# A change to a kernel

A Trainium2 kernel in raw Bass. Each change is traced through the code before it is run; then its result is given, and at the end why.

## The inputs

From the reference program:

~~~python
D_MODEL = 1024
BATCH = 1
SEQ = 256
DEPTH = 2
DEC_BATCH = 8
DEC_SEQ = 4
PAST_LEN = 2048
PAGE_SIZE = 128
RET_HEADS = 4
RET_DK = 64
RET_DV = 128
ML_HEADS = 4
ML_DH = 128
CONV_W = 4
RW_HEADS = 8
RW_DH = 64
RW_LORA_W = 64
RW_LORA_A = 64
RW_LORA_G = 128
RET_W = RET_HEADS * RET_DV
ML_W = ML_HEADS * ML_DH
RW_W = RW_HEADS * RW_DH
BRANCH_W = RET_W
N_BRANCH = 3
RW_COLS = 3 * RW_W + RW_LORA_W + RW_LORA_A + RW_LORA_G
IN_SPLITS = (RET_HEADS * RET_DK, RET_HEADS * RET_DK, RET_W, RET_W,
             ML_W, ML_W, ML_HEADS, ML_HEADS, ML_W,
             RW_COLS, N_BRANCH * D_MODEL)
RW_SPLITS = (RW_W, RW_W, RW_W, RW_LORA_W, RW_LORA_A, RW_LORA_G)
N_IN = sum(IN_SPLITS)
D_FF = 2816
N_EXPERTS = 8
TOP_K = 2
D_FF_EXPERT = 1408
N_DENSE = (DEPTH + 1) // 2
N_MOE = DEPTH // 2
CHUNK = 128
NORM_EPS = 1e-6
GN_EPS = 1e-5
RW_GN_EPS = 64e-5
ROPE_BASE = 10000.0
RW_DECAY_SCALE = 0.606531
kernel_name = 'hybrid_retention_mlstm_rwkv7_moe_step'
~~~

The reference program's inputs, by name, type and shape:

~~~text
x_prompt: float32 [1, 256, 1024]
x_sample: float32 [8, 4, 1024]
state_ret: float32 [2, 8, 4, 64, 128]
state_mlstm_C: float32 [2, 8, 4, 128, 128]
state_mlstm_n: float32 [2, 8, 4, 128]
state_mlstm_m: float32 [2, 8, 4]
state_mlstm_conv: float32 [2, 8, 3, 512]
state_rwkv: float32 [2, 8, 8, 64, 64]
state_rwkv_shift: float32 [2, 8, 1792]
norm_mix: float32 [2, 1024]
w_in: float32 [2, 1024, 7944]
ret_gn: float32 [2, 512]
ml_conv_w: float32 [2, 4, 512]
ml_conv_b: float32 [2, 512]
ml_wq: float32 [2, 4, 128, 128]
ml_wk: float32 [2, 4, 128, 128]
ml_bi: float32 [2, 4]
ml_bf: float32 [2, 4]
ml_gn: float32 [2, 512]
ml_skip: float32 [2, 512]
rw_mu: float32 [2, 1792]
rw_w0: float32 [2, 512]
rw_w2: float32 [2, 64, 512]
rw_a0: float32 [2, 512]
rw_a2: float32 [2, 64, 512]
rw_g2: float32 [2, 128, 512]
rw_kk: float32 [2, 512]
rw_ka: float32 [2, 512]
rw_rk: float32 [2, 512]
rw_gn_w: float32 [2, 512]
rw_gn_b: float32 [2, 512]
w_branch: float32 [2, 3, 512, 1024]
w_out: float32 [2, 1024, 1024]
norm_ffn: float32 [2, 1024]
ffn_w_gate: float32 [1, 1024, 2816]
ffn_w_up: float32 [1, 1024, 2816]
ffn_w_down: float32 [1, 2816, 1024]
moe_router: float32 [1, 1024, 8]
moe_w_gate: float32 [1, 8, 1024, 1408]
moe_w_up: float32 [1, 8, 1024, 1408]
moe_w_down: float32 [1, 8, 1408, 1024]
final_norm: float32 [1024]
~~~

## The kernel

This version passes the check below. Parts that the changes do not touch are left out, as marked.

~~~python
from contextlib import ExitStack
import concourse.bass as bass
import numpy as np
from concourse import mybir
F32 = mybir.dt.float32
ACT = mybir.ActivationFunctionType
ALU = mybir.AluOpType
AX_X = mybir.AxisListType.X
P = 128
DEPTH = 2
D = 1024
KT = D // P
# ... lines 13 to 51 left out
NJOIN = sum(LEVEL_GROUPS)
# ... lines 53 to 158 left out
def most_extra_passes():
    best = {0: 0}
    for rank, width in enumerate(WIDTHS):
        for spent, passes in list(best.items()):
            for extra, tokens in enumerate(range(width + 1, most_tokens(rank) + 1, LOOPW), 1):
# ... lines 164 to 167 left out
assert all(most_tokens(r) <= w + OVERS * LOOPW for r, w in enumerate(WIDTHS))
# ... lines 169 to 195 left out
    def __init__(self, sem, per_layer=1):
        self.sem, self.per = sem, per_layer
    def __call__(self, layer, k=1):
        return self.sem, layer * self.per + k
class Part:
    def __init__(self, whole, offset):
        self.sem, self.whole, self.offset = whole.sem, whole, offset
    def __call__(self, layer, k=1):
        return self.whole(layer, self.offset + k)
class Turns:
    def __init__(self):
        self.turn, self.used = 0, [0] * RING
    def take(self):
        s = self.turn % RING
        n = self.used[s]
        self.turn, self.used[s] = self.turn + 1, n + 1
        return s, n
    def pass_over(self, n):
        for _ in range(n):
            self.take()
    def last_use(self, s):
        return self.used[s]
    def loop(self, i, turns):
        inner = Turns()
        inner.turn = self.turn
        per = [0] * RING
        for k in range(turns):
            per[(self.turn + k) % RING] += 1
        inner.used = [self.used[s] + i * per[s] for s in range(RING)]
        return inner
    def after(self, passes, turns):
        for k in range(turns):
            self.used[(self.turn + k) % RING] += passes
        self.turn += passes * turns
HALF = T // 2
# ... lines 231 to 238 stand in the diff
FIRST_SLOT = [0 if u % 3 == 0 else 2 * (u % 3) for u in range(ND)]
FIRST_SLOT[-2:] = [2, 0]
ENDED = [0]
for _kind, _ in DENSE:
    ENDED.append(ENDED[-1] + (1 if _kind == "gu" else 2))
def before_in_slots(u):
    return max((v for v in range(u) if FIRST_SLOT[v] == FIRST_SLOT[u]), default=None)
def loads_into(u):
    n = 0
    for v in range(u + 1):
        if FIRST_SLOT[v] == FIRST_SLOT[u]:
            n += 2 if DENSE[v][0] == "down" and DENSE[v][1][0] == 1 else 1
    return n
def dense_loads(n):
    return loads_into(max(v for v in range(ND) if FIRST_SLOT[v] == n // 2 * 2))
def hidden_chunk(i):
    return 2 * i // 8
TOKENS_AT = [0] + [1 + DENSE.index(("gu", _end // 2 - 1)) for _, _end in CHUNKS]
def slab_spent(u, side):
    return STEP_AT[(1, 2) if DENSE[u][0] == "gu" and side == 0 else (1 if DENSE[u][0] == "gu" else side, 4)]
GROUPS = ([("mx", j) for j in range(4)] + [("mif", 0)] + [("mv", j) for j in range(5)] +
          [("rq", j) for j in range(2)] + [("rk", j) for j in range(2)] + [("rv", j) for j in range(5)] +
          [("mo", j) for j in range(4)] + [("rg", j) for j in range(4)] + [("zrw", j) for j in range(ZT)])
NG = len(GROUPS)
# ... lines 263 to 273 left out
assert sum(n for _, n in PLACES) == PRODUCTS * NEARLY_DONE, sum(n for _, n in PLACES)
def units_at(place, product):
    first = 0
# ... lines 277 to 281 left out
def through(kind):
    return 1 + max(n for n, g in enumerate(GROUPS) if g[0] == kind)
# ... lines 284 to 289 left out
NPROJ = sum(not piece_of(*g)[2] for g in GROUPS)
def seq4(ap):
    return ap.rearrange("p (b t) -> p b t", t=ST)
def build(nc, a, o):
    with ExitStack() as ctx:
        def sb(name, shape):
            return ctx.enter_context(nc.sbuf_tensor(name, shape, F32))
        def sig(name, per_layer=1):
            return Signal(ctx.enter_context(nc.semaphore(name)), per_layer)
# ... lines 299 to 301 left out
        ring = sb("ring", [P, RING, SLOT])
# ... lines 303 to 394 left out
        PL = at(25662, NP4, 4 + SB)
# ... lines 396 to 423 left out
        def dense_blocks(u, side):
            if DENSE[u][0] == "gu":
                o = SLOT // 2 * side
                return [dense_slot(u, m)[:, o + 512 * k:o + 512 * k + 512] for m in range(2) for k in range(2)]
            w = P * pairs_of(u)
            return [dense_slot(u, side)[:, w * n:w * n + w] for n in range(4)]
        def pairs_of(u):
            if DENSE[u][0] == "gu":
                return KT // 2
            first, end = CHUNKS[DENSE[u][1][0]]
            return (end - first) // 2
        def weight_sum(u, side, n):
            return WSUM[u % 2][side][:, n - 1, 0:P * pairs_of(u)]
        def part_rows(u, side):
            return PARTS[u % 2][:, 2 * side:2 * side + 2, :]
        def moving(u):
            if DENSE[u][0] == "gu":
                return xn, XT
            c = DENSE[u][1][0]
# ... lines 443 to 470 left out
        assert D + MB // TB * T <= LW["router"]
        pick_two = xn[:, 0:MB // TB, :]
        chosen = y_ret
        pcon = small(NPC)
        lg, top, gt, eq, cum, ex, pos, slot, sel1, sel2 = (small(3, NE) for _ in range(10))
        over = [small(3, NE) for _ in range(OVERS)]
        few, total, own = small(3), small(3), small(3)
        cnt, key, rank, place, width, blocks, upto, before, first, jump = (small(NE) for _ in range(10))
        beats, where = small(NE, NE), small(NE, NE)
        limit, more = small(OVERS, NE), small(OVERS, NE)
        order = small(PLAN_N)
        ended, begun = small(MAXEXTRA, NE), small(MAXEXTRA, NE)
        parts, q = small(4, 3, NE), small(4, 3)
        plan = ctx.enter_context(nc.sbuf_tensor("plan", [1, PLAN_N], mybir.dt.int32))
        def PCON(name, w, rows=P, off=0):
            return pcon[0:rows, PC[name] + off:PC[name] + off + w]
        slot_ld = [sig(f"slot_loaded{s}") for s in range(RING)]
        slot_fr = [sig(f"slab_used{s}") for s in range(RING)]
        ld_head, ld_con, ld_x, ld_lw, ld_hist = sig("ld_head"), sig("ld_con"), sig("ld_x"), sig("ld_lw"), sig("ld_hist")
        ld_c0, ld_n0, ld_ret, ld_rw = sig("ld_c0"), sig("ld_n0"), sig("ld_ret"), sig("ld_rw")
        st_ml, st_small, st_ret, st_rw, st_rws, st_y = (sig("st_ml"), sig("st_small"), sig("st_ret"), sig("st_rw"),
                                                             sig("st_rw_sample"), sig("st_y"))
        dch, ach = sig("vector_chain"), sig("scalar_chain")
        nm_sq, nm_sqv, nm_root, nm_xn = sig("nm_squares_scalar"), sig("nm_squares_vector"), sig("nm_root"), sig("nm_xn", 8)
# ... lines 495 to 502 stand in the diff
        ml_col, ml_colv = sig("ml_col"), sig("ml_colv")
        mqk_p, mqk_e, kdec_ok = sig("mqk_p", 11), sig("mqk_e", 11), sig("kdec_ok")
        ml_bc, ml_wl, ml_ex, ml_pw = sig("ml_bc", 4), sig("ml_wl", 4), sig("ml_ex", 4), sig("ml_pw", 4)
        ml_s = sig("ml_scores", 4)
        ml_nd, ml_ad, ml_h = sig("ml_nd", 4), sig("ml_ad", 4), sig("ml_h", 4)
        ml_cp, ml_cpe, ml_sc, ml_sca = sig("ml_cp"), sig("ml_cpe"), sig("ml_sc", 2), sig("ml_sca", 2)
        ml_zero, ml_samples, ml_sample_v = sig("ml_zero"), sig("ml_samples", 3), sig("ml_samples_vector", 3)
# ... lines 510 to 516 stand in the diff
            return hn_tensor.sem, 2 * q + 1
        def hn_spread(q):
            return hn_tensor.sem, 2 * q + 2
        r_tensor, r_vector, r_scalar = sig("retention_tensor", 12), sig("retention_vector", 8), sig("retention_scalar", 7)
        r_sw, r_kt, r_os, r_ot, r_sp, r_ss = (Part(r_tensor, k) for k in (0, 4, 7, 8, 9, 10))
        r_qr, r_ktd, r_pw = (Part(r_vector, k) for k in (0, 1, 4))
        r_sc, r_o, r_ssa = sig("r_sc", 4), sig("r_o", 4), sig("r_ssa", 2)
        r_oe, r_ose, r_ote, r_spe = (Part(r_scalar, k) for k in (0, 4, 5, 6))
        w_tensor, w_scalar, w_vector = sig("rwkv_tensor", 34), sig("rwkv_scalar", 23), sig("rwkv_vector", 24)
        w_lora, w_ss, w_bo, w_vt, w_g1, w_g2 = (Part(w_tensor, k) for k in (0, 12, 14, 16, 21, 31))
        w_thl, w_lorae, w_ssq, w_boe, w_E, w_vte = (Part(w_scalar, k) for k in (0, 1, 13, 14, 15, 18))
        w_zs, w_sq, w_kr, w_rk, w_kd, w_bd, w_F, w_pre, w_g1e, w_g2e, w_x0, w_km, w_umv = (Part(w_vector, k) for k in
                                                                          (0, 1, 2, 3, 4, 5, 6, 7, 8, 18, 21, 22, 23))
        w_zuv, rw_y, w_ob = sig("w_zero", 4), sig("rw_y"), sig("w_ob", 6)
        w_y, w_ye, w_p, w_pe = sig("w_y", NJOIN), sig("w_ye", NJOIN), sig("w_p", NJOIN), sig("w_pe", NJOIN)
        w_am0, w_am, w_xt = sig("w_first_mask"), sig("w_level_mask", len(LEVELS) - 1), sig("w_transposed", NJOIN)
        def join(m, g):
            return sum(LEVEL_GROUPS[:m]) + g + 1
        w_bt, w_bte = sig("w_bt", 5), sig("w_bte", 5)
        w_r, w_rn, w_u, w_ue, w_s, w_su = (sig("w_r", 5), sig("w_rn", 5), sig("w_u", 5), sig("w_ue", 5),
                                           sig("w_s", 4), sig("w_su", 4))
        w_oe = sig("w_oe", 6)
        w_bk, w_uma = sig("w_decayed_b", 2), sig("w_masked_scalar")
        w_st, w_sta = sig("w_st", 8), sig("w_sta", 8)
# ... lines 541 to 546 stand in the diff
        def part_copied(u, side, n):
            silus = sum(DENSE[v][0] == "gu" for v in range(u + (n == 4 and side == 1)))
            return d_copy.sem, 8 * u + 2 * (n - 1) + side + 1 + silus
# ... lines 550 to 556 stand in the diff
            return d_add.sem, 6 * u + 2 * n + side + 1
        def dense_loaded(u, side):
            return e_ld[FIRST_SLOT[u] + side].sem, 16 * loads_into(u)
        def expert_loads(k):
            return 16 * dense_loads(k) if k < 6 else 0
        def dense_x(k):
            return d_end.sem, ENDED[ND - 2] + k // 2 + 1
        rt_p, rt_v = sig("route_tensor", 4), sig("route_vector", 7)
        rt_part, rt_lg, rt_pos, rt_ct = (Part(rt_p, k) for k in range(4))
        rt_lp, rt_e, rt_sel, plan_ok, rt_q, rt_cr, extra_ok = (Part(rt_v, k) for k in range(7))
        rt_zero = sig("route_zero")
        rt_ex, rt_bc, rt_cha, rt_chd = sig("rt_ex"), sig("rt_bc"), sig("chosen_scalar"), sig("chosen_vector")
        xt_p, xt_a, xt_d = sig("xt_p"), sig("xt_a"), sig("xt_d")
        picked, in_ok, out_ok = sig("pick_chain"), sig("pick_in_ok"), sig("pick_out_ok")
        ga_p, ga_a, ga_d = sig("gather_p"), sig("gather_a"), sig("gather_d")
        e_ld = [sig(f"expert_slab_loaded{s}") for s in range(ETURNS)]
        e_used, e_gate, e_silu, e_hid = sig("expert_slab_used"), sig("expert_gate"), sig("expert_silu"), sig("expert_hidden")
        yg_a, yg_d = sig("yg_a"), sig("yg_d")
        sc_p, sc_e = sig("scatter_p"), sig("scatter_e")
        TOK = ((0, P), (P, P), (TP, TS))
        def vector_squares(n):
            if n == 3:
                return (0, KT - 1)
            return tuple(range(0, KT // 2) if n == 0 else range(KT - 1, KT))
        def square_done(n, k):
            mine = vector_squares(n)
            if k in mine:
                return nm_sqv.sem, sum(len(vector_squares(i)) + 1 for i in range(n)) + mine.index(k) + 1
            others = [i for i in range(KT) if i not in mine]
            return nm_sq.sem, sum(KT - len(vector_squares(i)) for i in range(n)) + others.index(k) + 1
        def rstd_done(n):
            return nm_sqv.sem, sum(len(vector_squares(i)) + 1 for i in range(n + 1))
        def norm_bank(n):
            return 0 if n == 3 else 4
        def sum_bank(n):
            return (3, 0, 3, 5, 4)[n]
        block = ctx.enter_context(nc.Block())
        @block.sync
        def _(sp):
            turns = Turns()
            def load(turns, src, width):
                s, n = turns.take()
                if not isinstance(n, int) or n > 0:
                    sp.wait_ge(slot_fr[s].sem, n)
                sp.dma_start(ring[:, s, 0:width], src).then_inc(slot_ld[s].sem, 16)
            def dense_load(u):
                kind, which = DENSE[u]
# ... lines 604 to 610 stand in the diff
                        sp.wait_ge(slot_fr[s].sem, turns.last_use(s))
                    to = dense_slot(u, side)
                    if kind == "gu":
                        sp.dma_start(to, a["gu"][2 * which + side]).then_inc(e_ld[n].sem, 16)
                        continue
                    (first, end), d = CHUNKS[which[0]], 4 * which[1] + 2 * side
                    to = to[:, 0:2 * P * (end - first)].rearrange("p (d n) -> p d n", d=2)
                    for e in range(2):
                        f0, f1 = max(first, FT * e), min(end, FT * e + FT)
                        if f0 < f1:
                            src = a["down"][KT * e + d:KT * e + d + 2, :, P * (f0 - FT * e):P * (f1 - FT * e)]
                            sp.dma_start(to[:, :, P * (f0 - first):P * (f1 - first)], src.rearrange("d p n -> p d n"))\
                                .then_inc(e_ld[n].sem, 16)
            sp.dma_start(X[:, 0:KT // 2, :], a["x"][:, 0:KT // 2, :]).then_inc(ld_head.sem, 16)
            sp.dma_start(X[:, KT // 2:, :], a["x"][:, KT // 2:, :]).then_inc(ld_x.sem, 16)
            for l in range(DEPTH):
                if l > 0:
                    sp.wait_ge(*x_mix(l - 1, 8))
                    sp.wait_ge(*nm_xn(2 * l - 1, KT))
# ... lines 630 to 635 stand in the diff
                        sp.dma_start(lw[:, :], a["lw"][l]).then_inc(ld_lw.sem, 16)
                    if l == 0 and k == RING - 1:
                        sp.dma_start(gate_bias[:, :], a["bias"]).then_inc(ld_con.sem, 16)
                        sp.dma_start(m0[:, :, :], a["m0"]).then_inc(ld_con.sem, 16)
                        sp.dma_start(con[:, CON_HEAD:], a["con"][:, CON_HEAD:]).then_inc(ld_con.sem, 16)
                rounds = len(UNITS) // 4 - 1
                with sp.Fori(0, rounds) as j:
                    inner = turns.loop(j, 4)
                    for k in range(4):
                        slab = a["mix"][l, bass.ds(j * 4 + (len(EARLY) + k), 1), :, 0:12 * P]
                        load(inner, slab.rearrange("a p n -> p (a n)"), 12 * P)
                turns.after(rounds, 4)
                def first_expert(slabs):
                    for k in slabs:
                        src = a["egu"][k] if k < FT else a["edown"][k - FT, :, 0:D * len(DOWN[k - FT])]
                        sp.dma_start(eslab(k), src).then_inc(e_ld[k].sem, 16)
                sp.wait_ge(*w_sta(l, 8))
                for q in range(2):
                    r = slice(CH * q, CH * q + CH)
                    sp.dma_start(o["rw_s"][l, r, :, :, CH * q:CH * q + CH], S0_rw[r]).then_inc(st_rws.sem, 16)
                if l > 0:
                    sp.wait_ge(*rw_y(l))
                    sp.wait_ge(st_rw.sem, 32 * (l + 1))
                    sp.wait_ge(st_rws.sem, 32 * (l + 1))
                    sp.dma_start(pcon, a["pcon"]).then_inc(ld_con.sem, 16)
# ... lines 661 to 664 left out
                if l == 0:
                    sp.wait_ge(*rw_y(l))
# ... lines 667 to 671 left out
                if l == 0:
                    for u in range(1, ND):
                        dense_load(u)
                    continue
                def expert(p, e):
                    for k in range(ETURNS):
                        sp.wait_ge(e_used.sem, p * ETURNS + (k + 1 - ETURNS))
                        if isinstance(p, int):
                            j = (k - IN_FLIGHT) % ETURNS
                            sp.wait_ge(e_ld[j].sem, p * 16 + (16 if k >= IN_FLIGHT else 0) + expert_loads(j))
# ... lines 682 to 686 left out
                        sp.dma_start(eslab(k)[:, 0:width], src.rearrange("a p n -> p (a n)")).then_inc(e_ld[k].sem, 16)
                for _ in range(RING):
                    s, n = turns.take()
                    sp.wait_ge(slot_fr[s].sem, n)
                    first_expert([s])
                sp.wait_ge(*nm_ms(2 * l + 1))
                first_expert([*range(RING, FREE), ETURNS - 1])
                sp.wait_ge(*plan_ok(0))
                for p in range(1, FIXED):
                    expert(p, sp.value_load(plan[0:1, p:p + 1], min_val=0, max_val=NE - 1))
                sp.wait_ge(*extra_ok(0))
                npass = sp.value_load(plan[0:1, PLAN_N - 1:PLAN_N], min_val=1, max_val=1 + MAXEXTRA)
                with sp.Fori(0, npass) as i:
                    expert(i + FIXED, sp.value_load(plan[0:1, bass.ds(i + FIXED, 1)], min_val=0, max_val=NE - 1))
            for k, n in ((0, 4), (4, 2), (6, 1), (7, 1)):
                sp.wait_ge(*nm_xn(2 * DEPTH, k + n))
                sp.dma_start(o["y"][:, k:k + n, :], xn[:, k:k + n, :]).then_inc(st_y.sem, 16)
            sp.wait_ge(st_y.sem, 64)
        @block.tensor
        def _(pe):
# ... lines 707 to 731 left out
            def groups(l, first, end):
                for n in range(first, end):
# ... lines 734 to 737 left out
                    if kind == "mif":
                        pe.wait_ge(*if_beside(l))
# ... lines 740 to 742 left out
                        last.then_inc(if_part.sem, 1)
# ... lines 744 to 750 left out
                    for k in range(KT):
                        if n == AFTER_IF and k == 4:
                            pe.wait_ge(ld_con.sem, 48)
                            pe.wait_ge(*if_copy(l))
# ... lines 755 to 806 left out
            def mlstm_qk(l):
                pe.wait_ge(*xc_ok(l))
# ... lines 809 to 830 left out
            def sample_scores(l):
                for h in range(NH):
                    for v, src in enumerate((rows[0:NH, 0, TP:T], rows[0:NH, 3, TP:T], arow[0:NH, :], rows[0:NH, 2, TP:T])):
# ... lines 834 to 882 left out
            def mlstm_state(l):
# ... lines 884 to 896 left out
                for g in range(2):
                    pe.wait_ge(*(ml_sca(l) if g else ml_cpe(l)))
                    if not g:
                        pe.wait_ge(*ml_out(l))
# ... lines 901 to 1156 left out
            def rwkv_sample_state(l, g):
                pe.wait_ge(*(w_umv, w_uma)[g](l))
                for j in range(NP4):
# ... lines 1160 to 1163 left out
                    if g == 1:
                        pe.wait_ge(*w_sta(l, j + 1))
# ... lines 1166 to 1209 left out
            def closing(l):
                pe.wait_ge(*u_sig(l, NEARLY_DONE))
                pe.wait_ge(*w_sta(l, 8))
                base = 24 * l + NEARLY_DONE
                with pe.Fori(0, 2) as i:
# ... lines 1215 to 1222 left out
                    pe.wait_ge(*rw_y(l))
# ... lines 1224 to 1239 left out
            def route():
# ... lines 1241 to 1247 left out
                for k in vector_squares(3):
                    pe.wait_ge(*square_done(3, k))
                    for i, (c0, m) in enumerate(TOK):
# ... lines 1251 to 1253 left out
                def token_tiles(first, end):
                    for n in range(first, end):
# ... lines 1256 to 1263 left out
                for i, (c0, m) in enumerate(TOK):
# ... lines 1265 to 1275 left out
            def choices():
                pe.wait_ge(*rt_q(0))
                for i, (c0, m) in enumerate(TOK):
                    last = pe.transpose(ps[0:4, 6, c0:c0 + m], q[0:m, :, i], C("ident", m, m))
                last.then_inc(rt_ct.sem, 1)
            def broadcast_choices():
                pe.wait_ge(*rt_cr(0))
                for v, bank in enumerate((7, 4, 5, 6)):
# ... lines 1284 to 1346 left out
            def down(p, blocks):
                for k, tiles in enumerate(DOWN):
                    slab_ = loaded(p, FT + k)
                    for t, f in enumerate(tiles):
# ... lines 1351 to 1375 left out
            def feed_forward():
                tok = 0
                for u, (kind, which) in enumerate(DENSE):
                    first_of = kind == "gu" and which == 0 or kind == "down" and which[1] == 0
                    for side, product in STEPS:
                        a11, a12, a21, a22 = dense_blocks(u, side)
                        whole, sums = moving(u)
                        n, low, high = pairs_of(u), slice(0, HALF), slice(HALF, T)
                        if product == 1:
                            if u > 0:
                                pe.wait_ge(*part_copied(u - 1, side, 4))
                            for m in range(2):
                                if kind == "gu" or m == side:
                                    pe.wait_ge(*dense_loaded(u, m))
                            if kind == "down" and first_of and side == 0:
                                pe.wait_ge(d_end.sem, ENDED[1 + max(v for v in range(u) if DENSE[v][0] == "gu" and
                                                                    hidden_chunk(DENSE[v][1]) == which[0])])
# ... lines 1393 to 1398 left out
                        if product in (6, 5, 7, 3):
                            pe.wait_ge(*weights_summed(u, side, {6: 2, 5: 1, 7: 3, 3: 4}[product]))
# ... lines 1401 to 1404 left out
                        for k in range(n):
# ... lines 1406 to 1408 left out
                            left, right = {
                                1: (a11[:, c], whole[:, k, low]),
                                2: (a12[:, c], whole[:, n + k, low]),
                                3: (weight_sum(u, side, 4)[:, c], whole[:, n + k, high]),
                                4: (a22[:, c], sums[:, 3, k, :]),
                                5: (weight_sum(u, side, 1)[:, c], sums[:, 0, k, :]),
                                6: (weight_sum(u, side, 2)[:, c], sums[:, 1, k, :]),
                                7: (weight_sum(u, side, 3)[:, c], sums[:, 2, k, :]),
# ... lines 1417 to 1421 left out
                pe.wait_ge(*part_copied(ND - 1, 1, 4))
                pe.wait_ge(*part_added(ND - 1, 1, 2))
            pe.wait_ge(ld_head.sem, 32)
            for l in range(DEPTH):
# ... lines 1426 to 1472 left out
                pe.wait_ge(*w_sta(l, 6))
# ... lines 1474 to 1487 left out
        def _(act):
# ... lines 1489 to 1495 left out
            def norm(n, npass=None):
                if n % 2 == 1:
                    act.wait_ge(st_rw.sem, 32 * (n // 2 + 1))
                    act.wait_ge(st_rws.sem, 32 * (n // 2 + 1))
# ... lines 1500 to 1526 left out
            def projections(l, first, end):
                for n in range(first, end):
# ... lines 1529 to 1533 left out
                    if kind == "mif":
                        act.wait_ge(*if_part(l))
                        A(rows[:, 2, :], ps[:, n % 4, 0:T], ACT.Copy).then_inc(if_copy.sem, 1)
                    if is_last:
                        act.wait_ge(slot_fr[current[1]].sem, current[2] + 1)
                    else:
                        act.wait_ge(*proj(l, sum(not piece_of(*g)[2] for g in GROUPS[:n + 1])))
# ... lines 1541 to 1627 left out
            def rwkv_prepare(l):
# ... lines 1629 to 1636 left out
                for j in range(4):
                    act.wait_ge(*w_lora(l, 2 * j + 2))
                    for q, (to, bias) in enumerate(((rw_lw, "w0"), (rw_a, "a0"))):
# ... lines 1640 to 1699 left out
            def unit_gates(l, place, first=0, end=None):
                for u in units_at(place, KT)[first:end]:
# ... lines 1702 to 1713 left out
            def feed_forward():
                for u, (kind, _) in enumerate(DENSE):
                    rows_ = [part_rows(u, side) for side in range(2)]
                    def copy(side, n):
                        act.wait_ge(*product_done(u, side, (1, 6, 7, 4)[n - 1]))
                        to = (rows_[side][:, 0, 0:HALF], rows_[side][:, 0, HALF:T], rows_[side][:, 1, HALF:T],
                              rows_[side][:, 1, 0:HALF])[n - 1]
                        A(to, ps[:, dense_bank(side, 1), 0:HALF], ACT.Silu if n == 4 and side == 0 and kind == "gu" else ACT.Copy)\
# ... lines 1722 to 1728 left out
                    if kind == "gu":
# ... lines 1730 to 1779 left out
            for l in range(DEPTH):
                norm(2 * l)
                projections(l, 0, AT_CONV)
                act.wait_ge(*conv_acc(l))
                A(xc, xc, ACT.Silu).then_inc(xc_ok.sem, 1)
# ... lines 1785 to 1812 left out
        def _(dve):
# ... lines 1814 to 1816 left out
            MUL, ADD, SUB, MAX, MIN = ALU.mult, ALU.add, ALU.subtract, ALU.max, ALU.min
# ... lines 1818 to 1823 left out
            def end(ap, n):
# ... lines 1825 to 1880 left out
            def conv(l):
                for j in range(4):
# ... lines 1883 to 1885 left out
                    if j == 1:
                        dve.wait_ge(ld_lw.sem, 16 * (l + 1))
                        w = lw[:, LW["if"]:LW["if"] + KT * IF].rearrange("p (k c) -> p k c", k=KT)
                        dve.tensor_copy(w[:, :, NH:2 * NH], w[:, :, TS:TS + NH]).then_inc(if_beside.sem, 1)
# ... lines 1890 to 1902 left out
                last.then_inc(conv_acc.sem, 1)
# ... lines 1904 to 1908 left out
                conv_out_ok(l)
            def conv_out_ok(l):
                dve.sem_inc(co_ok.sem, 1)
            def mlstm_gates(l):
# ... lines 1913 to 1925 left out
                m0b = end(m0[:, l, :], ST)
# ... lines 1927 to 1940 left out
            def mlstm_keys(l):
                dve.wait_ge(*mqk_e(l, 11))
                for i in range(2):
                    v = mkt[:, i, :].rearrange("p (h e) -> p h e", h=NH)
                    last = TT(v, v, end(gwc[:, 8 * i + 4:8 * i + 8], P), MUL)
# ... lines 1946 to 1948 left out
                TT(nqs.rearrange("p h (b t) -> p h b t", t=ST), q, end(n0.rearrange("p (b h) -> p h b", b=SB), ST), MUL)
                dve.wait_ge(*ml_zero(l))
                dve.tensor_copy(mqm.rearrange("p h (b x) -> p h b x", b=SB)[:, :, :, 0:ST], q).then_inc(ml_qm.sem, 1)
            def mlstm_head(l, h):
# ... lines 1953 to 1969 left out
                if h == 1:
                    link(TSC(kts, kts, gs[:, 1:2], None, MUL))
                    TT(kbm, mid(kts, SB), end(C("bmask", SB), P), MUL).then_inc(ml_kb.sem, 1)
# ... lines 1973 to 1985 left out
            def mlstm_state(l):
                link(TT(n_out[:, NH:], n0, aL.rearrange("p b h -> p (b h)"), MUL))
                dve.wait_ge(*ml_cpe(l))
                TT(n_out[:, NH:], n_out[:, NH:], ps[:, 5, 8:8 + SB * NH], ADD).then_inc(ml_out.sem, 1)
# ... lines 1990 to 2006 left out
            def retention(l):
# ... lines 2008 to 2017 left out
                for i in range(2):
# ... lines 2019 to 2021 left out
                    TT(dst, src, end(C("kdec", NH, P, NH * i), DK), MUL).then_inc(r_ktd.sem, 1)
                dve.wait_ge(*r_kt(l, 3))
                TT(rkbm, mid(ps[:, 6, 0:DK], SB), end(C("kdec_s", SB), DK), MUL)
# ... lines 2025 to 2044 left out
            def rwkv_prepare(l):
# ... lines 2046 to 2050 left out
                dve.sem_inc(so_ok.sem, 1)
# ... lines 2052 to 2179 left out
            def rwkv_chunks(l):
# ... lines 2181 to 2184 left out
                def decay(g):
                    t = S0_rw[:, 4 * g:4 * g + 4, :, :]
                    return TT(t, t, end(PL[:, :, 4 + 4 * g:8 + 4 * g].rearrange("p j b -> p b j"), CH), MUL)
                for c in range(NC - 1):
# ... lines 2189 to 2196 left out
                    TT(S_rw, src if c == 0 else S_rw, end(PL[:, :, c], CH), MUL).then_inc(w_su.sem, 1)
# ... lines 2198 to 2208 left out
                for g in range(2):
                    for j in range(NP4):
                        dve.wait_ge(*w_st(l, 4 * g + j + 1))
                        t = S0_rw[:, 4 * g:4 * g + 4, j, :]
                        TT(t, t, ps[:, SAMPLE_BANK[j], 256 * g:256 * g + 256].rearrange("p (b v) -> p b v", b=4), ADD)\
                            .then_inc(w_sta.sem, 1)
            def rwkv_finish(l):
# ... lines 2216 to 2222 left out
                TT(y_rw[:, :, :], rw_o, rw_g, MUL).then_inc(rw_y.sem, 1)
            def unit_sums(l, place, first=0, end=None):
                for u in units_at(place, PRODUCTS)[first:end]:
# ... lines 2226 to 2235 left out
            def closing(l):
# ... lines 2237 to 2244 left out
                        dve.wait_ge(u_mul.sem, i * 4 + (base + k + 1))
                        m = mixed[:, bass.ds(i * 4 + k, 1), :].rearrange("p a n -> p (a n)")
                        TT(m, m, gates[:, k, :], ADD).then_inc(u_add.sem, 1)
                turns.after(2, 4)
                if l == 1:
                    dve.wait_ge(st_rw.sem, 32 * (l + 1))
                    dve.wait_ge(st_rws.sem, 32 * (l + 1))
                for d in range(KT):
                    if l == 1 and d == 1:
                        dve.wait_ge(*x_mix(l, 1))
                        link(TT(norm_sq[:, 0, :], X[:, 0, :], X[:, 0, :], MUL))
                    if l == 1 and d > 1:
                        dve.wait_ge(*square_done(3, d - 1))
                        last = TT(norm_sq[:, 0, :], norm_sq[:, 0, :], norm_sq[:, d - 1, :], ADD)
                        if d < KT - 1:
                            link(last)
                        else:
                            last.then_inc(nm_sqv.sem, 1)
                    if d % 2 == 0:
                        s, used = turns.take()
                        dve.wait_ge(*f_out(l, d // 2 + 1))
                    else:
                        dve.wait_ge(slot_fr[s].sem, used + 1)
                    TT(X[:, d, :], X[:, d, :], ps[:, 6 + d % 2, 0:T], ADD).then_inc(x_mix.sem, 1)
                    if l == 0 and d == 0:
# ... lines 2270 to 2276 stand in the diff
                link(dve.memset(lg, 0.0))
                dve.wait_ge(*rt_part(0))
                dve.tensor_copy(gate[:, 0, :], ps[:, 6, 0:T]).then_inc(rt_lp.sem, 1)
                dve.wait_ge(*nm_root(3))
                dve.reciprocal(rstd[:, 0:2], rstd[:, 0:2])
                dve.reciprocal(rstd[0:TS, 2:3], rstd[0:TS, 2:3]).then_inc(nm_sqv.sem, 1)
                dve.wait_ge(*rstd_done(3))
                dve.wait_ge(*rt_lg(0))
                TT(lg[:, 0:2, :], ps[:, 7, 0:16].rearrange("p (i e) -> p i e", i=2), end(rstd[:, 0:2], NE), MUL)
                link(TSC(lg[0:TS, 2, :], ps[0:TS, 7, 16:24], rstd[0:TS, 2:3], None, MUL))
                for i in range(3):
                    last = dve.max(top[:, i, :], lg[:, i, :])
                link(last)
                v1 = top[:, :, 1:2].broadcast_to([P, 3, NE])
                TT(gt, lg, v1, ALU.is_gt)
                TT(eq, lg, v1, ALU.is_equal)
                link(TT(ex, lg, top[:, :, 0:1].broadcast_to([P, 3, NE]), SUB))
                dve.sem_inc(rt_e.sem, 1)
                for i in range(3):
                    dve.tensor_tensor_scan(cum[:, i, :], eq[:, i, :], eq[:, i, :], 0.0, ADD, ALU.bypass)
                link(dve.reduce_sum(few, gt, AX_X))
                link(TSC(few, few, -1.0, 2.0, MUL, ADD))
                link(TT(cum, cum, end(few, NE), ALU.is_le))
                link(TT(eq, eq, cum, MUL))
                link(TT(gt, gt, eq, ADD))
                dve.wait_ge(ld_con.sem, 64)
                link(TT(gt, gt, end(PCON("valid", 3), NE), MUL))
# ... lines 2304 to 2324 left out
                link(TT(ex, ex, end(total, NE), MUL))
# ... lines 2326 to 2328 left out
                link(TT(beats, mid(key, NE), end(key, NE), ALU.is_gt))
                link(dve.reduce_sum(rank, beats, AX_X))
                link(TT(where, mid(rank, NE), end(PCON("ranks", NE), NE), ALU.is_equal))
# ... lines 2332 to 2340 left out
                link(TT(limit, mid(width, OVERS), end(PCON("steps", OVERS), NE), ADD))
# ... lines 2342 to 2359 left out
            def extra_passes():
                def choices(t):
                    return mid(t[0:1, :], MAXEXTRA), end(PCON("extras", MAXEXTRA, 1), NE)
# ... lines 2363 to 2436 left out
                for p in range(FIXED):
                    expert(p, PASSES[p], token_blocks(p), PASSES[p + 1], p == 0)
                    if p < FIXED - 1:
                        gathered(p + 1, PASSES[p + 1])
                    downed(p, token_blocks(p))
                npass = dve.value_load(plan[0:1, PLAN_N - 1:PLAN_N], min_val=1, max_val=1 + MAXEXTRA)
                with dve.Fori(0, npass) as i:
                    gathered(i + FIXED, LOOPW)
                    expert(i + FIXED, LOOPW, token_blocks(FIXED), LOOPW, False)
                    downed(i + FIXED, token_blocks(FIXED))
                for e in range(2):
                    scattered(npass + (FIXED - 1), e, LAST_BANK[e])
                return npass
            def token_sums(count, whole, sums, n):
                low, high = slice(0, HALF), slice(HALF, T)
                b11, b12, b21, b22 = (whole[:, r, c] for r in (slice(0, n), slice(n, 2 * n)) for c in (low, high))
                t1, t2, t3, t4 = (sums[:, i, 0:n, :] for i in range(4))
                if count == 0:
                    dve.wait_ge(*nm_xn(1, KT // 2))
                TT(t1, b12, b11, SUB).then_inc(d_sum.sem, 1)
                if count == 0:
                    dve.wait_ge(*nm_xn(1, KT))
                dve.wait_ge(*tokens_summed(count, 1))
                TT(t2, b22, t1, SUB).then_inc(d_sum.sem, 1)
                TT(t3, b22, b12, SUB).then_inc(d_sum.sem, 1)
# ... lines 2462 to 2468 stand in the diff
                        for m in range(2):
                            if DENSE[u][0] == "gu" or m == side:
                                dve.wait_ge(*dense_loaded(u, m))
                        last = TT(s1, a21, a22, ADD)
                    elif n == 2:
                        dve.wait_ge(*weights_summed(u, side, 1))
                        last = TT(s2, s1, a11, SUB)
                    elif n == 3:
                        last = TT(s3, a11, a21, SUB)
                    else:
                        dve.wait_ge(*weights_summed(u, side, 2))
                        last = TT(s4, a12, s2, SUB)
                    last.then_inc(d_sum.sem, 1)
            def add_part(u, side, n):
                row, cols, bank, product = ((0, slice(0, HALF), 2, 2), (1, slice(HALF, T), 4, 5), (0, slice(HALF, T), 4, 3))[n]
                dve.wait_ge(*part_copied(u, side, (1, 3, 2)[n]))
                dve.wait_ge(*product_done(u, side, product))
                t = part_rows(u, side)[:, row, cols]
                TT(t, t, ps[:, bank + side, 0:HALF], ADD).then_inc(d_add.sem, 1)
            def end_unit(u):
                kind, which = DENSE[u]
                dve.wait_ge(*part_copied(u, 1, 4))
                dve.wait_ge(*part_added(u, 1, 2))
                if kind == "gu":
                    dve.wait_ge(*silu_done(u))
                    c = hidden_chunk(which)
                    f = 2 * which - CHUNKS[c][0]
                    TT(HID[c % 2][:, f:f + 2, :], part_rows(u, 0), part_rows(u, 1), MUL).then_inc(d_end.sem, 1)
                    if 2 * which + 2 == CHUNKS[c][1]:
                        dve.wait_ge(d_end.sem, ENDED[u + 1])
                        token_sums(c + 1, HID[c % 2], HIDT[c % 2], (CHUNKS[c][1] - CHUNKS[c][0]) // 2)
                    return
                if which[0] > 0:
                    dve.wait_ge(d_end.sem, ENDED[1 + DENSE.index(("down", (which[0] - 1, which[1])))])
                for side in range(2):
                    d = 4 * which[1] + 2 * side
                    TT(X[:, d:d + 2, :], X[:, d:d + 2, :], part_rows(u, side), ADD).then_inc(d_end.sem, 1)
            def feed_forward():
                token_sums(0, xn, XT, KT // 2)
                for u in range(ND):
                    if u > 0:
                        end_unit(u - 1)
# ... lines 2511 to 2523 stand in the diff
            dve.wait_ge(ld_head.sem, 32)
            for l in range(DEPTH):
                turns.pass_over(len(EARLY))
                norm(2 * l)
                histories(l)
                conv(l)
                mlstm_gates(l)
                mlstm_keys(l)
                for h in range(NH):
                    mlstm_head(l, h)
                mlstm_state(l)
                head_norm(3 * l, ml_o, ml_sq, lambda: mlstm_finish(l))
                dve.wait_ge(*hn_y(l, 1))
                retention(l)
                head_norm(3 * l + 1, ret_o, ret_sq, lambda: retention_finish(l))
                dve.wait_ge(*hn_y(l, 2))
                rwkv_prepare(l)
                rwkv_gram(l)
                rwkv_invert(l)
                rwkv_chunks(l)
                head_norm(3 * l + 2, rw_o, rw_sq, lambda: rwkv_finish(l))
                closing(l)
                if l == 0:
                    norm(2 * l + 1)
                    feed_forward()
                else:
                    route()
                    npass = experts()
# ... lines 2552 to 2559 stand in the diff
                pool.dma_start(prev[:, :], a["prev"][l]).then_inc(ld_hist.sem, 16)
                pool.memset(mqm, 0.0)
                pool.memset(qdm, 0.0).then_inc(ml_zero.sem, 1)
                pool.wait_ge(*co_ok(l))
                pool.dma_start(C0, a["C"][l]).then_inc(ld_c0.sem, 16)
                pool.dma_start(n0, a["n"][l]).then_inc(ld_n0.sem, 16)
                pool.dma_start(o["conv"][l], conv_out[:, :, :]).then_inc(st_small.sem, 16)
                pool.wait_ge(*ml_sca(l, 2))
                pool.wait_ge(*ml_out(l))
                pool.wait_ge(*ml_cpe(l))
                pool.dma_start(o["m"][l], m_out[:, :]).then_inc(st_ml.sem, 16)
                pool.dma_start(o["n"][l], n_out[:, :]).then_inc(st_ml.sem, 16)
                pool.dma_start(o["C_p"][l], Cp).then_inc(st_ml.sem, 16)
                pool.dma_start(o["C_s"][l], C0).then_inc(st_ml.sem, 16)
                pool.wait_ge(*hn_y(l, 1))
                pool.dma_start(dec, a["dec"].rearrange("p (h w) -> p h w", h=NH)).then_inc(ld_ret.sem, 16)
                pool.dma_start(S0_ret, a["ret"][l]).then_inc(ld_ret.sem, 16)
                pool.wait_ge(*r_spe(l))
                pool.dma_start(o["ret_p"][l], Sp_ret).then_inc(st_ret.sem, 16)
                pool.wait_ge(*r_ssa(l, 2))
                pool.dma_start(o["ret_s"][l], S0_ret).then_inc(st_ret.sem, 16)
                pool.wait_ge(*hn_y(l, 2))
                pool.wait_ge(st_ml.sem, 64 * (l + 1))
                pool.wait_ge(st_ret.sem, 32 * (l + 1))
                pool.memset(UV[0:CH, :, :], 0.0).then_inc(w_zuv.sem, 1)
                pool.wait_ge(*w_zuv(l, 1))
                pool.memset(UV[CH:P, NC - 1, :], 0.0).then_inc(w_zuv.sem, 1)
                for k, t in enumerate((BK, KR)):
# ... lines 2588 to 2590 left out
                pool.wait_ge(*so_ok(l))
# ... lines 2592 to 2603 left out
                for q in range(2):
                    r = slice(CH * q, CH * q + CH)
                    pool.dma_start(o["rw_p"][l, r, :, CH * q:CH * q + CH], S_rw[r]).then_inc(st_rw.sem, 16)
# ... lines 2607 to 2609 left out
            for s, n in ((st_small, 32), (st_ml, 64), (st_ret, 32), (st_rw, 32), (st_rws, 32)):
                pool.wait_ge(s.sem, n * DEPTH)
def kernel(**inputs):
# ... lines 2613 to 2636 left out
    first = {"rq": 0, "rk": 256, "rv": 512, "rg": 1024, "mx": 1536, "mv": 2048, "mo": 2568, "zrw": 3080}
# ... lines 2638 to 2640 left out
    for n, (kind, j) in enumerate(EARLY + UNITS + OUTS):
# ... lines 2642 to 2654 left out
    arrays["gu"] = _np.concatenate([cut(half(f["ffn_w_gate"], 1)), cut(half(f["ffn_w_up"], 1))], 2)
# ... lines 2656 to 2660 left out
    for k, tiles in enumerate(DOWN):
# ... lines 2662 to 2706 left out
~~~

## The check

Each version is built for the chip and then run in the instruction-level simulator with its race detector on. The run must end, and the outputs must be finite and agree with the reference within bounds. A version can fail by a data race, a semaphore race, a deadlock, NaN or inf, wrong values, a read of memory that it has not written, or a refusal by the build. The simulator fills memory that was never written with NaN and refuses most reads of bytes that still belong to an earlier tile. The race detector takes semaphore waits and drains, with what follows from them, as order. Queue order serves between TensorE's matmuls and transposes, except in the row-tile case below; on another engine it does not order a compute instruction's write after an earlier compute instruction's read, whatever the distance. It also counts as data races, when nothing orders them, two engines on one PSUM bank and 32-partition quadrant, reads included; two matmuls from different row tiles of one tiling mode into one bank and quadrant; and two Pool instructions in which different Q7 cores both read or both write the same 16 partitions, the cores being counted from each operand's start partition. A wait on an engine's compute instruction covers its earlier compute instructions. Most reads of SBUF or PSUM bytes last written under another tensor's name are refused, padding included.

## Change 1, to the kernel above

~~~diff
--- before.py
+++ after.py
@@ -231,8 +231,8 @@
 CHUNKS = ((0, 8), (8, 16), (16, 2 * FT))
 STEPS = ((0, 1), (1, 1), (0, 2), (0, 6), (1, 2), (1, 6), (0, 5), (0, 7), (1, 5), (1, 7), (0, 4), (0, 3), (1, 4), (1, 3))
 STEP_AT = {step: n + 1 for n, step in enumerate(STEPS)}
-SUM_STEPS = ((0, 1), (1, 1), (0, 3), (0, 2), (1, 2), (1, 3), (0, 4), (1, 4))
-SUM_AT = {step: n + 1 for n, step in enumerate(SUM_STEPS)}
+SUM_STEPS = (1, 3, 2, 4)
+SUM_AT = {n: i + 1 for i, n in enumerate(SUM_STEPS)}
 DENSE = ([("gu", i) for i in range(5)] + [("down", (0, c)) for c in range(2)] + [("gu", i) for i in range(5, FT)] +
          [("down", (c, i)) for c in (1, 2) for i in range(2)])
 ND = len(DENSE)
@@ -495,8 +495,9 @@
         nm_tensor, nm_gain = sig("nm_tensor", 2), sig("nm_gained", KT)
         nm_ms, nm_bc = (Part(nm_tensor, k) for k in range(2))
         proj, evac = sig("proj", NPROJ), sig("evac", NG)
-        if_part, if_copy, if_beside = sig("if_parts"), sig("if_parts_copied"), sig("if_side_by_side")
-        conv_acc, xc_ok = sig("conv_acc"), sig("xc_ok")
+        if_part, if_copy = sig("if_parts"), sig("if_parts_copied")
+        conv_v, xc_ok = sig("conv_vector", 4), sig("xc_ok")
+        if_beside, conv_acc, co_ok, so_ok = (Part(conv_v, k) for k in range(4))
         gate_v, gate_s = sig("gate_rows_vector", 2), sig("gate_rows_scalar", 3)
         u_abs, lf_ok = Part(gate_v, 0), Part(gate_v, 1)
         u_exp, gr_ok, er_ok = Part(gate_s, 0), Part(gate_s, 1), Part(gate_s, 2)
@@ -510,7 +511,7 @@
         ml_sa, ml_sv, ml_st = (Part(ml_samples, k) for k in range(3))
         ml_qm, ml_so, ml_kb = (Part(ml_sample_v, k) for k in (0, 2, 1))
         ml_oe = sig("ml_sample_out")
-        ml_out, co_ok, so_ok = sig("ml_out"), sig("conv_out_ok"), sig("shift_out_ok")
+        ml_out = sig("ml_out")
         hn_c, hn_s, hn_x, hn_y = sig("hn_c", 12), sig("hn_s", 12), sig("hn_x", 12), sig("hn_y", 3)
         hn_tensor, hn_q, hn_r, hn_used = sig("hn_tensor", 6), sig("hn_root", 3), sig("hn_reciprocal", 3), sig("hn_used")
         def hn_sum(q):
@@ -541,6 +542,7 @@
         u_gate, u_sig, u_mul, u_add = sig("unit_gate", 24), sig("unit_sigmoid", 24), sig("unit_product", 24), sig("unit_sum", 24)
         f_out, x_mix = sig("f_out", 4), sig("x_mix", 8)
         d_prod, d_copy = sig("dense_product"), sig("dense_part_copied")
+        d_pool = sig("dense_pool_sum")
         d_sum, d_add, d_end = sig("dense_sum"), sig("dense_part_added"), sig("dense_unit_ended")
         def product_done(u, side, product):
             return d_prod.sem, len(STEPS) * u + STEP_AT[side, product]
@@ -550,7 +552,9 @@
         def silu_done(u):
             return d_copy.sem, part_copied(u, 0, 4)[1] + 1
         def weights_summed(u, side, n):
-            return d_sum.sem, len(SUM_STEPS) * u + SUM_AT[side, n] + 4 * sum(v < u for v in TOKENS_AT)
+            if side == 1:
+                return d_pool.sem, len(SUM_STEPS) * u + SUM_AT[n]
+            return d_sum.sem, len(SUM_STEPS) * u + SUM_AT[n] + 4 * sum(v < u for v in TOKENS_AT)
         def tokens_summed(count, n):
             return d_sum.sem, len(SUM_STEPS) * (TOKENS_AT[count] + 1) + 4 * count + n
         def part_added(u, side, n):
@@ -604,7 +608,8 @@
                 for side in range(2):
                     n, last = FIRST_SLOT[u] + side, before_in_slots(u)
                     if last is not None:
-                        sp.wait_ge(*weights_summed(last, 1, 4))
+                        for m in range(2):
+                            sp.wait_ge(*weights_summed(last, m, 4))
                         sp.wait_ge(d_prod.sem, len(STEPS) * last + slab_spent(last, side))
                     elif n >= 2:
                         s = RING_AT[n - 2]
@@ -630,6 +635,7 @@
                 for k in range(len(EARLY)):
                     if l > 0 and k < RING:
                         u = max(v for v in range(ND) if FIRST_SLOT[v] == 2 + k // 2 * 2)
+                        sp.wait_ge(*weights_summed(u, 1, 4))
                         sp.wait_ge(d_prod.sem, len(STEPS) * u + slab_spent(u, k % 2))
                     load(turns, a["mix"][l, k], SLOT)
                     if k == 1:
@@ -2270,7 +2276,7 @@
                         dve.wait_ge(st_rw.sem, 32)
                         dve.wait_ge(st_rws.sem, 32)
                     if l == 0 and d < 4:
-                        weight_sums(0, 2 * d, 2 * d + 2)
+                        weight_sums(0, d, d + 1)
             def route():
                 dve.wait_ge(*x_mix(1, KT))
                 TT(norm_sq[:, KT - 1, :], X[:, KT - 1, :], X[:, KT - 1, :], MUL).then_inc(nm_sqv.sem, 1)
@@ -2462,7 +2468,8 @@
                 dve.wait_ge(*tokens_summed(count, 2))
                 TT(t4, b21, t2, SUB).then_inc(d_sum.sem, 1)
             def weight_sums(u, first, end):
-                for side, n in SUM_STEPS[first:end]:
+                for n in SUM_STEPS[first:end]:
+                    side = 0
                     a11, a12, a21, a22 = dense_blocks(u, side)
                     s1, s2, s3, s4 = (weight_sum(u, side, i) for i in range(1, 5))
                     if n == 1:
@@ -2511,13 +2518,13 @@
                     add_part(u, 0, 0)
                     add_part(u, 1, 0)
                     if u + 1 < ND:
-                        weight_sums(u + 1, 0, 4)
+                        weight_sums(u + 1, 0, 2)
                     add_part(u, 0, 1)
                     if u + 1 < ND:
-                        weight_sums(u + 1, 4, 6)
+                        weight_sums(u + 1, 2, 3)
                     add_part(u, 1, 1)
                     if u + 1 < ND:
-                        weight_sums(u + 1, 6, 8)
+                        weight_sums(u + 1, 3, 4)
                     add_part(u, 0, 2)
                     add_part(u, 1, 2)
                 end_unit(ND - 1)
@@ -2552,8 +2559,28 @@
             norm(2 * DEPTH, npass)
         @block.gpsimd
         def _(pool):
+            def weight_sums(u):
+                a11, a12, a21, a22 = dense_blocks(u, 1)
+                s1, s2, s3, s4 = (weight_sum(u, 1, i) for i in range(1, 5))
+                for m in range(2):
+                    if DENSE[u][0] == "gu" or m == 1:
+                        pool.wait_ge(*dense_loaded(u, m))
+                if u >= 2:
+                    pool.wait_ge(*product_done(u - 2, 1, 3))
+                pool.tensor_tensor(s1, a21, a22, ALU.add).then_inc(d_pool.sem, 1)
+                pool.tensor_tensor(s3, a11, a21, ALU.subtract).then_inc(d_pool.sem, 1)
+                pool.wait_ge(*weights_summed(u, 1, 1))
+                pool.tensor_tensor(s2, s1, a11, ALU.subtract).then_inc(d_pool.sem, 1)
+                pool.wait_ge(*weights_summed(u, 1, 2))
+                pool.tensor_tensor(s4, a12, s2, ALU.subtract).then_inc(d_pool.sem, 1)
             for l in range(DEPTH):
                 if l > 0:
+                    pool.wait_ge(*rw_y(l - 1))
+                    pool.wait_ge(*w_sta(l - 1, 8))
+                    pool.wait_ge(st_rw.sem, 32)
+                    pool.wait_ge(st_rws.sem, 32)
+                    for u in range(ND):
+                        weight_sums(u)
                     pool.wait_ge(*dense_x(KT - 1))
                     pool.wait_ge(*w_zs(l - 1))
                 pool.dma_start(hist[:, :], a["hist"][l]).then_inc(ld_hist.sem, 16)
~~~

### Trace

1. The hunks in order.
 - `SUM_STEPS` falls from eight (side, n) pairs to `(1, 3, 2, 4)`, so `SUM_AT = {1:1, 3:2, 2:3, 4:4}`.
 - `if_beside`, `conv_acc`, `co_ok` and `so_ok` become parts 0 to 3 of one semaphore `conv_v`, four per layer. Their separate semaphores go.
 - `d_pool` is new. `weights_summed(u, 1, n)` points at it and side 0 stays on `d_sum`.
 - `dense_load` waits for both sides' fourth sums. The layer-1 `EARLY` loads also wait for the Pool sum.
 - `closing` does one side-0 sum for each d < 4. DVE `weight_sums` handles side 0 only, and the slices in `feed_forward` become 0:2, 2:3, 3:4.
 - Pool gains `weight_sums(u)` for side 1 and runs it for all u at the head of layer 1, after four waits.

2. Count of `d_sum`. `closing` runs d = 0..3 and emits n = 1, 3, 2, 4 for u = 0, giving values 1 to 4. `token_sums(0)` then gives 5 to 8, and `tokens_summed(0, n)` = 4·1 + 0 + n agrees. For u = 1, `weights_summed(1, 0, 1)` = 4 + 1 + 4 = 9, which is the ninth increment. In the middle, `TOKENS_AT[1]` is 4, because gu 3 has index 3. `end_unit(3)` runs at the head of u = 4, after the sums for u = 0..4 (20) and one token group (4). The formula gives 4·5 + 4 + n, so it agrees. For u = 5 two entries lie below 5, hence 20 + 8 + 1 = 29, which follows 28. At u = 16 no further weight sums are made. The counts hold.

3. DVE data order on side 0. s2 = s1 − a11 sits behind `weights_summed(u, side, 1)`, and s4 = a12 − s2 behind value 3, which is n = 2. s3 reads only loaded blocks. For `gu`, n = 1 waits for both halves; for `down` it waits for slot 0 alone, which is all that side 0 reads. The removed side-1 wait has no DVE reader left. Closed.

4. Pool counts. Four increments per u come in the order s1, s3, s2, s4, which are 4u+1 to 4u+4. `weights_summed(u,1,2)` is 4u+3, the s2 increment, before s4 reads it. Could s3's increment stand in for s1's at 4u+1? Each Q7 core takes instructions in order and completion needs all eight, as the Trainium skill's GPSIMD page states, so s3 cannot complete before s1. The waits before s2 and s4 also meet that page's rule that queue order is no barrier between cores. The printed slices narrow no partitions, and each core keeps its own 16.

5. Reuse of `WSUM[u % 2][1]`. For u = 2 Pool waits `product_done(0, 1, 3)`, which is 14. Step 14 is (1, 3), the last, and it waits on `weights_summed(0, 1, 4)`. So PE has read s1 to s4 of u = 0, and Pool's own reads of s1 and s2 are complete. For u = 16 the wait is 14·15 = 210, the end of u = 14. No write overtakes a read.

6. Slab reuse against Pool reads. `dense_load` for u = 3 goes to slot 0, last used by u = 0, and waits for both fourth sums and the spent product. Pool's fourth sum covers its earlier reads. For layer 1, k = 0, 1 give slot 2 and u = 15; k = 2, 3 give slot 4 and u = 14. Both are `down`. The added wait covers side 1.
 Does side 0 stay covered, when `slab_spent` for k even is (0, 4), step 11, and needs no fourth sum? DVE emits that sum before `add_part(u-1, 0, 2)`, which reads bank 4, and step 7 of u writes that bank. The PE wait that joins them is in lines left out, but the relative place of the fourth DVE sum is unchanged.

7. Deadlock. Pool u waits for `dense_loaded(u)` and PE unit u−2. The load of u waits for sums and products of an earlier unit. PE unit u waits for Pool u. DVE makes the sums of u+1 between its `add_part` calls of u, which wait for products of u. Every edge points back or to a load. Pool's new entry waits (`rw_y(0)`, `w_sta(0,8)`, `st_rw` 32, `st_rws` 32) are met in layer 0, with the `st_rw` DMAs issued before by Pool itself. Its later layer-1 DMAs already waited for `dense_x(KT - 1)`. No cycle.

8. The `conv_v` merge. DVE increments in the order `if_beside` (inside `conv`, j == 1), `conv_acc`, `co_ok`, `so_ok`: 1, 2, 3, 4, and 5 to 8 in layer 1. All are DVE increments, once per layer. `co_ok` and `so_ok` are raised by `dve.sem_inc`. Could the bare increment arrive before the instruction that carries `conv_acc`? The Trainium skill's PSUM page warns that a sequencer increment may precede completion. Lines 1904 to 1908 stand between and are left out. `co_ok` also licenses the DMA of `conv_out`, so a completion wait is expected there, though what it covers is not printed. `rt_e` is the same form, and there a `link` stands directly before `dve.sem_inc`. `so_ok` comes after mLSTM and retention waits such as `hn_y(l, 2)`, which long follow `conv_acc`. This remains a small open risk.

9. Earliest write by Pool. Side-1 sums of u = 0 used to be written from d = 0 in `closing`, after `f_out`; now they may start while `closing` still loops over gates. u = 1 was written in `feed_forward`, after `norm(1)`; now it may start once slab 1 lands. Does `WSUM` share bytes with anything still live? The DVE waits before the old sums were `st_rw` 32 and `st_rws` 32, so those bytes plausibly belong to RWKV state and scratch. Pool carries both, plus `rw_y` and `w_sta(…, 8)`, which end the RWKV reads on PE, ACT and DVE. Whether `WSUM[1][1]` also overlaps `norm_sq`, `gates` or `mixed` lies in the layout lines left out. No printed line shows an overlap.

10. Operands. Pool reads and writes SBUF fp32 only; no PSUM enters its sums. Add and subtract on two tensors are ordinary Pool work. A core takes 2D slices of equal width: 512 for gu, and P·`pairs_of(u)` (512 or 384) for `down`. Values equal the former DVE formulas. Nothing is read before it is written: PE waits through `weights_summed(u, side, …)`, which selects `d_pool` for side 1.

11. Weighing. No certain fault stands in the printed lines. The riskiest new access is Pool's early write of `WSUM[0][1]` and `WSUM[1][1]`; `pool.wait_ge(*rw_y(l - 1))` with the state waits orders it against the RWKV scratch, and a hidden overlap with closing or norm buffers would be a data race. The bare increment on `conv_v` comes second, as a possible semaphore race. The forecast is that the version passes, with a data race the likeliest failure.

Verdict before the run: it passes the check (chance of passing: 69 in 100).

### Result

The version passed the check. It also gave the right result on a Trainium2 chip.

## Why change 1 passed

A near version failed with a data race:

~~~text
RaceCondition: Single-core race (core 0)
WRITE(ring) without proper synchronization with prior op READ(ring) which is Pool instruction #97, but this WRITE is only synchronized with Pool instructions through #96. The current op is SDMA packets on HWDGE queue of SP (qSPDynamicHW) engines 0,1,2,3,4,5,6,7,8,9,10,11,12,13,14,15 (#94 on engine 0).
Prior Instruction I-16931 :  PL TensorTensor wait:S[dense_pool_sum]>=63 out=[dt.float32@arena_set+21930:[[26900, 128], [1, 384]]] in=[dt.float32@ring_set+384:[[8192, 128], [1, 384]], dt.float32@arena_set+20906:[[26900, 128], [1, 384]]] op=AluOpType.subtract  update:S[dense_pool_sum]++1
[cut]
~~~

From that version to this one:

~~~diff
--- before.py
+++ after.py
@@ -636,4 +636,5 @@
                     if l > 0 and k < RING:
                         u = max(v for v in range(ND) if FIRST_SLOT[v] == 2 + k // 2 * 2)
+                        sp.wait_ge(*weights_summed(u, 1, 4))
                         sp.wait_ge(d_prod.sem, len(STEPS) * u + slab_spent(u, k % 2))
                     load(turns, a["mix"][l, k], SLOT)
~~~

The weakest place is the layer-1 `EARLY` load over ring slabs that Pool still reads. For k = 1, u is 15, a `down` unit, and `slab_spent(15, 1)` is `STEP_AT[(1, 4)]` = 13. Product (1, 4) multiplies a22 by a token sum and needs no fourth weight sum; only step 14, (1, 3), waits for `weights_summed(u, 1, 4)`. The wait on `d_prod` therefore does not cover `pool.tensor_tensor(s4, a12, s2, ALU.subtract)`. It does reach s2, because PE takes that sum for (1, 6), step 6.

The near version shows this gap. Its message names a Pool subtract that waits for `dense_pool_sum` >= 63 = 4·15 + 3, reads 384 columns of `ring` at offset 384 (a12) and is #97; the SP write was ordered only through #96, the s2 subtract. `sp.wait_ge(*weights_summed(u, 1, 4))` asks for 64, the s4 increment itself, so the read has ended before the slab is loaded.

Before the change DVE made this sum ahead of `add_part(u - 1, 0, 2)`, which reads the bank that step 7 of u overwrites. DVE order likely protected it then; the PE bank wait is left out. The rule, that a write needs semaphore waits or drains, or what follows from them, to order it after every earlier read of its bytes by another engine, comes from the check and the message.

The trace in hindsight. Step 6 decided it: it took k = 0, 1 to u = 15 and k = 2, 3 to u = 14, and closed side 1 with "The added wait covers side 1." It did not show that step 13 leaves s4 uncovered, and step 11 ranked another access as riskiest. Recounted: the values 9 and 29 in step 2, 4u+3 in step 4, and 14 and 210 in step 5 all agree with the code.

Step 6 rested for side 0 on a left-out PE wait, and steps 8 and 9 rested partly on left-out lines. The passing check settles those doubts for the checker, and the chip run gave the right result.

To carry over. When reads of a shared slab move to another engine, check each load that overwrites the slab: a wait on a product covers only the sums that product, or one before it, consumed or otherwise waited for, directly or through another engine. Here the last sum feeds only the final product, one step after the one the load waited for.
